# Relayout of the mixing and output-projection weights in the staging half of the weight ring, with expert 0's slab loads issued earlier

A Trainium2 kernel in raw Bass, reviewed for correctness before it was run.

## The reference

~~~python
import jax, jax.numpy as jnp
from jax import lax
import numpy as np
D_MODEL = 1024
BATCH = 1
SEQ = 512
DEPTH = 1
HEAD_DIM = 64
NSA_HEADS = 8
NSA_KV_GROUPS = 2
FOX_HEADS = 8
ROT_DIM = HEAD_DIM // 4
ROPE_THETA = 500000.0
CMP_BLOCK = 32
CMP_STRIDE = 16
SEL_BLOCK = 64
N_SEL = 8
WINDOW = 512
Q_BLOCK = 128
N_EXPERTS = 32
TOP_K = 4
D_FF = D_MODEL
SWIGLU_ALPHA = 1.702
SWIGLU_LIMIT = 7.0
MOE_BLOCK = 128
NORM_EPS = 1e-6
NEG = -1e30
FORCE_BONUS = 1e4
NSA_Q = NSA_HEADS * HEAD_DIM
NSA_KV = NSA_KV_GROUPS * HEAD_DIM
NSA_GATE = NSA_HEADS * 3
FOX_W = FOX_HEADS * HEAD_DIM
IN_SIZES = [NSA_Q, NSA_KV, NSA_KV, NSA_KV, NSA_KV, NSA_KV, NSA_KV, NSA_GATE, FOX_W, FOX_W, FOX_W, FOX_HEADS, D_MODEL, D_MODEL]
IN_COLS = sum(IN_SIZES)
IN_SPLITS = [int(v) for v in np.cumsum(IN_SIZES)[:-1]]
kernel_name = 'hybrid_nsa_fox_moe_block'
def rms_norm(x, g):
    xf = x.astype(jnp.float32)
    y = xf * lax.rsqrt(jnp.mean(xf * xf, axis=-1, keepdims=True) + NORM_EPS)
    return (y * g.astype(jnp.float32)).astype(x.dtype)
def masked_softmax(logits, mask):
    l = jnp.where(mask, logits.astype(jnp.float32), NEG)
    return jnp.where(mask, jax.nn.softmax(l, axis=-1), 0.0)
def partial_rope(x, positions):
    freqs = ROPE_THETA ** (-jnp.arange(0, ROT_DIM, 2, dtype=jnp.float32) / ROT_DIM)
    ang = positions.astype(jnp.float32)[..., None] * freqs
    cos, sin = jnp.cos(ang)[:, :, None, :], jnp.sin(ang)[:, :, None, :]
    xr = x[..., :ROT_DIM].astype(jnp.float32)
    x1, x2 = xr[..., :ROT_DIM // 2], xr[..., ROT_DIM // 2:]
    rot = jnp.concatenate([x1 * cos - x2 * sin, x2 * cos + x1 * sin], axis=-1)
    return jnp.concatenate([rot.astype(x.dtype), x[..., ROT_DIM:]], axis=-1)
def compress_blocks(kv, pos_emb, w1, w2):
    B, S, G, DH = kv.shape
    n_c = (S - CMP_BLOCK) // CMP_STRIDE + 1
    idx = np.arange(n_c)[:, None] * CMP_STRIDE + np.arange(CMP_BLOCK)[None, :]
    blk = kv[:, idx] + pos_emb[None, None, :, None, :]
    blk = jnp.moveaxis(blk, 3, 2).reshape(B, n_c, G, CMP_BLOCK * DH)
    return jax.nn.gelu(blk @ w1) @ w2
def nsa_mixer(q, k_c, v_c, k_s, v_s, k_w, v_w, gate_logits, positions, cmp_pos_emb, cmp_w1, cmp_w2):
    B, S = q.shape[:2]
    G, HPG, DH = NSA_KV_GROUPS, NSA_HEADS // NSA_KV_GROUPS, HEAD_DIM
    scale = DH ** -0.5
    n_q = S // Q_BLOCK
    q = q.reshape(B, S, NSA_HEADS, DH)
    k_c, v_c, k_s, v_s, k_w, v_w = [a.reshape(B, S, G, DH) for a in (k_c, v_c, k_s, v_s, k_w, v_w)]
    t = jnp.arange(S)
    kcmp = compress_blocks(k_c, cmp_pos_emb[0], cmp_w1[0], cmp_w2[0])
    vcmp = compress_blocks(v_c, cmp_pos_emb[1], cmp_w1[1], cmp_w2[1])
    n_c = kcmp.shape[1]
    cmp_end = jnp.arange(n_c) * CMP_STRIDE + CMP_BLOCK - 1
    cmp_mask = cmp_end[None, :] <= t[:, None]
    qg = q.reshape(B, S, G, HPG, DH)
    logits = jnp.einsum('bsghd,bcgd->bghsc', qg, kcmp) * scale
    p_cmp = masked_softmax(logits, cmp_mask)
    o_c = jnp.einsum('bghsc,bcgd->bsghd', p_cmp.astype(vcmp.dtype), vcmp).reshape(B, S, NSA_HEADS, DH)
    n_sb = S // SEL_BLOCK
    n_sel = min(N_SEL, n_sb)
    ci = np.arange(n_c)[:, None] * CMP_STRIDE
    sj = np.arange(n_sb)[None, :] * SEL_BLOCK
    overlap = jnp.asarray(((ci < sj + SEL_BLOCK) & (ci + CMP_BLOCK > sj)).astype(np.float32))
    imp = jnp.einsum('bghsc,cj->bgsj', p_cmp, overlap)
    blk_id = jnp.arange(n_sb)[None, :]
    cur = (t // SEL_BLOCK)[:, None]
    valid = blk_id * SEL_BLOCK <= t[:, None]
    forced = (blk_id == 0) | (blk_id == cur) | (blk_id == cur - 1)
    score = jnp.where(forced, imp + FORCE_BONUS, jnp.where(valid, imp, NEG))
    _, sel_idx = lax.top_k(score, n_sel)
    q_r = partial_rope(q, positions).reshape(B, S, G, HPG, DH)
    k_s = partial_rope(k_s, positions)
    k_w = partial_rope(k_w, positions)
    q_blk = jnp.moveaxis(q_r.reshape(B, n_q, Q_BLOCK, G, HPG, DH), 1, 0)
    ks_blk = k_s.reshape(B, n_sb, SEL_BLOCK, G, DH).transpose(0, 3, 1, 2, 4)
    vs_blk = v_s.reshape(B, n_sb, SEL_BLOCK, G, DH).transpose(0, 3, 1, 2, 4)
    idx_blk = jnp.moveaxis(sel_idx.reshape(B, G, n_q, Q_BLOCK, n_sel), 2, 0)
    bi = jnp.arange(B)[:, None, None, None]
    gi = jnp.arange(G)[None, :, None, None]
    def sel_step(args):
        qb, ib, i = args
        tq = i * Q_BLOCK + jnp.arange(Q_BLOCK)
        kg = ks_blk[bi, gi, ib]
        vg = vs_blk[bi, gi, ib]
        lg = jnp.einsum('bqghd,bgqnkd->bgqhnk', qb, kg) * scale
        kpos = ib[..., None] * SEL_BLOCK + jnp.arange(SEL_BLOCK)
        mask = (kpos <= tq[:, None, None])[:, :, :, None].reshape(B, G, Q_BLOCK, 1, n_sel * SEL_BLOCK)
        p = masked_softmax(lg.reshape(B, G, Q_BLOCK, HPG, n_sel * SEL_BLOCK), mask)
        p = p.reshape(B, G, Q_BLOCK, HPG, n_sel, SEL_BLOCK).astype(vg.dtype)
        return jnp.einsum('bgqhnk,bgqnkd->bqghd', p, vg)
    o_s = lax.map(sel_step, (q_blk, idx_blk, jnp.arange(n_q)))
    o_s = jnp.moveaxis(o_s, 0, 1).reshape(B, S, NSA_HEADS, DH)
    kw_pad = jnp.pad(k_w, ((0, 0), (WINDOW, 0), (0, 0), (0, 0)))
    vw_pad = jnp.pad(v_w, ((0, 0), (WINDOW, 0), (0, 0), (0, 0)))
    def win_step(args):
        qb, i = args
        start = i * Q_BLOCK
        kb = lax.dynamic_slice_in_dim(kw_pad, start, WINDOW + Q_BLOCK, axis=1)
        vb = lax.dynamic_slice_in_dim(vw_pad, start, WINDOW + Q_BLOCK, axis=1)
        kpos = start - WINDOW + jnp.arange(WINDOW + Q_BLOCK)
        tq = start + jnp.arange(Q_BLOCK)
        mask = (kpos[None, :] <= tq[:, None]) & (kpos[None, :] > tq[:, None] - WINDOW) & (kpos[None, :] >= 0)
        lg = jnp.einsum('bqghd,bkgd->bgqhk', qb, kb) * scale
        p = masked_softmax(lg, mask[:, None, :]).astype(vb.dtype)
        return jnp.einsum('bgqhk,bkgd->bqghd', p, vb)
    o_w = lax.map(win_step, (q_blk, jnp.arange(n_q)))
    o_w = jnp.moveaxis(o_w, 0, 1).reshape(B, S, NSA_HEADS, DH)
    g = jax.nn.sigmoid(gate_logits.reshape(B, S, NSA_HEADS, 3)).astype(q.dtype)
    o = g[..., 0:1] * o_c + g[..., 1:2] * o_s + g[..., 2:3] * o_w
    return o.reshape(B, S, NSA_HEADS * DH)
def fox_mixer(q, k, v, f_logit, f_bias):
    B, S = q.shape[:2]
    H, DH = FOX_HEADS, HEAD_DIM
    scale = DH ** -0.5
    n_q = S // Q_BLOCK
    q, k, v = [a.reshape(B, S, H, DH) for a in (q, k, v)]
    log_f = jax.nn.log_sigmoid(f_logit.astype(jnp.float32) + f_bias.astype(jnp.float32))
    c = lax.cumsum(log_f, axis=1).transpose(0, 2, 1)
    q_blk = jnp.moveaxis(q.reshape(B, n_q, Q_BLOCK, H, DH), 1, 0)
    c_blk = jnp.moveaxis(c.reshape(B, H, n_q, Q_BLOCK), 2, 0)
    kpos = jnp.arange(S)
    def step(args):
        qb, cq, i = args
        tq = i * Q_BLOCK + jnp.arange(Q_BLOCK)
        lg = jnp.einsum('bqhd,bshd->bhqs', qb, k).astype(jnp.float32) * scale + (cq[..., None] - c[:, :, None, :])
        p = masked_softmax(lg, kpos[None, :] <= tq[:, None]).astype(v.dtype)
        return jnp.einsum('bhqs,bshd->bqhd', p, v)
    o = lax.map(step, (q_blk, c_blk, jnp.arange(n_q)))
    return jnp.moveaxis(o, 0, 1).reshape(B, S, H * DH)
def moe(h, router_w, router_b, w1, b1, w2, b2):
    B, S, D = h.shape
    T = B * S
    xt = h.reshape(T, D)
    logits = (xt @ router_w + router_b).astype(jnp.float32)
    top_v, top_i = lax.top_k(logits, TOP_K)
    gate = jax.nn.softmax(top_v, axis=-1)
    A = T * TOP_K
    flat_e = top_i.reshape(A)
    flat_tok = jnp.repeat(jnp.arange(T, dtype=jnp.int32), TOP_K)
    flat_w = gate.reshape(A)
    order = jnp.argsort(flat_e, stable=True)
    se, stok, sw = flat_e[order], flat_tok[order], flat_w[order]
    counts = jnp.zeros((N_EXPERTS,), jnp.int32).at[flat_e].add(1)
    padded = (counts + MOE_BLOCK - 1) // MOE_BLOCK * MOE_BLOCK
    start = jnp.cumsum(counts) - counts
    pend = jnp.cumsum(padded)
    pstart = pend - padded
    dest = pstart[se] + jnp.arange(A, dtype=jnp.int32) - start[se]
    nb = -(-A // MOE_BLOCK) + N_EXPERTS
    buf_tok = jnp.full((nb * MOE_BLOCK,), T, jnp.int32).at[dest].set(stok)
    buf_w = jnp.zeros((nb * MOE_BLOCK,), jnp.float32).at[dest].set(sw)
    blk_e = jnp.minimum(jnp.searchsorted(pend, jnp.arange(nb, dtype=jnp.int32) * MOE_BLOCK, side='right'), N_EXPERTS - 1)
    xin = jnp.concatenate([xt, jnp.zeros((1, D), xt.dtype)], axis=0)[buf_tok].reshape(nb, MOE_BLOCK, D)
    def expert_block(args):
        xb, e = args
        hc = xb @ w1[e] + b1[e]
        gt = jnp.minimum(hc[:, :D_FF], SWIGLU_LIMIT)
        up = jnp.clip(hc[:, D_FF:], -SWIGLU_LIMIT, SWIGLU_LIMIT)
        glu = gt * jax.nn.sigmoid(SWIGLU_ALPHA * gt)
        return ((up + 1.0) * glu) @ w2[e] + b2[e]
    y = lax.map(expert_block, (xin, blk_e)).reshape(nb * MOE_BLOCK, D)
    y = y * buf_w[:, None].astype(y.dtype)
    out = jnp.zeros((T + 1, D), y.dtype).at[buf_tok].add(y)[:T]
    return out.reshape(B, S, D)
def setup_inputs(seed: int = 0) -> dict:
    key = jax.random.key(seed)
    ks = jax.random.split(key, 20)
    L, D, E, F = DEPTH, D_MODEL, N_EXPERTS, D_FF
    nrm = lambda k, shape: jax.random.normal(k, shape, jnp.float32)
    return {
        'x': nrm(ks[0], (BATCH, SEQ, D)),
        'positions': jax.random.randint(ks[1], (BATCH, 1), 0, 1024, jnp.int32) + jnp.arange(SEQ, dtype=jnp.int32)[None, :],
        'norm1_g': 1.0 + 0.02 * nrm(ks[2], (L, D)),
        'w_in': nrm(ks[3], (L, D, IN_COLS)) * D ** -0.5,
        'cmp_pos_emb': 0.1 * nrm(ks[4], (L, 2, CMP_BLOCK, HEAD_DIM)),
        'cmp_w1': nrm(ks[5], (L, 2, CMP_BLOCK * HEAD_DIM, HEAD_DIM)) * (CMP_BLOCK * HEAD_DIM) ** -0.5,
        'cmp_w2': nrm(ks[6], (L, 2, HEAD_DIM, HEAD_DIM)) * HEAD_DIM ** -0.5,
        'fox_f_bias': 2.0 + 0.5 * nrm(ks[7], (L, FOX_HEADS)),
        'w_proj_nsa': nrm(ks[8], (L, NSA_Q, D)) * NSA_Q ** -0.5,
        'w_proj_fox': nrm(ks[9], (L, FOX_W, D)) * FOX_W ** -0.5,
        'w_out': nrm(ks[10], (L, D, D)) * D ** -0.5,
        'norm2_g': 1.0 + 0.02 * nrm(ks[11], (L, D)),
        'router_w': nrm(ks[12], (L, D, E)) * D ** -0.5,
        'router_b': 0.01 * nrm(ks[13], (L, E)),
        'expert_w1': nrm(ks[14], (L, E, D, 2 * F)) * D ** -0.5,
        'expert_b1': 0.01 * nrm(ks[15], (L, E, 2 * F)),
        'expert_w2': nrm(ks[16], (L, E, F, D)) * F ** -0.5,
        'expert_b2': 0.01 * nrm(ks[17], (L, E, D)),
        'norm_f_g': 1.0 + 0.02 * nrm(ks[18], (D,)),
    }
def reference(x, positions, norm1_g, w_in, cmp_pos_emb, cmp_w1, cmp_w2, fox_f_bias, w_proj_nsa, w_proj_fox, w_out, norm2_g, router_w, router_b, expert_w1, expert_b1, expert_w2, expert_b2, norm_f_g):
    for l in range(DEPTH):
        h = rms_norm(x, norm1_g[l])
        (nq, nkc, nvc, nks, nvs, nkw, nvw, ngate, fq, fk, fv, ff, gate_nsa, gate_fox) = jnp.split(h @ w_in[l], IN_SPLITS, axis=-1)
        o_nsa = nsa_mixer(nq, nkc, nvc, nks, nvs, nkw, nvw, ngate, positions, cmp_pos_emb[l], cmp_w1[l], cmp_w2[l])
        o_fox = fox_mixer(fq, fk, fv, ff, fox_f_bias[l])
        mixed = jax.nn.sigmoid(gate_nsa) * (o_nsa @ w_proj_nsa[l]) + jax.nn.sigmoid(gate_fox) * (o_fox @ w_proj_fox[l])
        x = x + mixed @ w_out[l]
        x = x + moe(rms_norm(x, norm2_g[l]), router_w[l], router_b[l], expert_w1[l], expert_b1[l], expert_w2[l], expert_b2[l])
    return rms_norm(x, norm_f_g)
_drawn_inputs = setup_inputs
def setup_inputs(seed=0):
    import zlib
    import numpy as np
    out = dict(_drawn_inputs(seed))
    spreads = {}
    factors = {'expert_b1': 8.0, 'expert_b2': 8.0, 'norm_f_g': 2.908}
    for name, (base, spread) in spreads.items():
        noise = np.random.default_rng([zlib.crc32(name.encode()), seed]).standard_normal(out[name].shape)
        drawn = base * np.exp(spread * noise) if base else spread * noise
        out[name] = __import__('jax').numpy.asarray(drawn.astype(out[name].dtype))
    for name, factor in factors.items():
        out[name] = (out[name] * factor).astype(out[name].dtype)
    return out
~~~

## The kernel before

This version passed the check below.

Parts that the change does not touch are left out, as marked.

~~~python
from contextlib import ExitStack
import numpy as np
import concourse.bass as bass
from concourse import mybir
F32 = mybir.dt.float32
BF16 = mybir.dt.bfloat16
F16 = mybir.dt.float16
I32 = mybir.dt.int32
ALU = mybir.AluOpType
ACT = mybir.ActivationFunctionType
AX = mybir.AxisListType
P = 128
S = 512
D = 1024
NT = S // P
NK = D // P
DH = 64
NH = 8
G = 2
HPG = NH // G
CB, CS = 32, 16
NC = (S - CB) // CS + 1
ROT = DH // 4
E = 32
TOPK = 4
F = D
TG = 32
NG = 3
CAP = NG * TG
MAX_EXTRA = (TOPK * S - 1) // (CAP + 1)
NX = 24
EPS = 1e-6
UNPLACED = 1024.0
PIECE = 2048.0
HOT_PARTS = ((0, 4), (4, 16), (16, E))
NEG = -1e30
SCALE = DH ** -0.5
ALPHA, LIMIT = 1.702, 7.0
SIZES = [NH * DH] + [G * DH] * 6 + [NH * 3] + [NH * DH] * 3 + [NH, D, D]
(C_Q, C_KC, C_VC, C_KS, C_VS, C_KW, C_VW, C_GATE, C_FQ, C_FK, C_FV, C_FF, C_GN, C_GF) = [
    int(v) for v in np.cumsum([0] + SIZES[:-1])]
N_SMALL = C_FQ - C_KC + NH
N_VW = P + NH * 3 + NH
NCP = 32
P_OFF = {3: 0, 2: 512, 0: 896, 1: 1024}
P_LEN = 1280
PT_OFF = {0: 0, 1: 4, 3: 7, 2: 8}
PT_FILLS = [[(0, 0), (0, 1), (0, 2), (0, 3)], [(1, 1), (1, 2), (1, 3), (3, 3)], [(2, 2), (2, 3)]]
SCORE_ORDER = [(1, 1), (0, 3), (1, 3), (0, 0), (0, 2), (1, 0), (1, 2), (0, 1)]
MAGIC = 1.5 * 2.0 ** 23
TWO_PI = 2 * np.pi
# ... lines 52 to 66 left out
PAIRS = NH // 2
PRE = (["hT%d" % c for c in range(NK)] + ["kc", "vc", "ks", "kw", "vs", "vw0", "vw1", "gn0", "gf0", "swks", "swkw",
       "ffT", "gn1", "gf1", "hkv", "cq", "gn2", "gf2", "kcmp", "vcmp", "q", "gn3", "gf3", "swq"])
BANKS = 8
SHARED, O_BANK, W0, W1 = 2, 5, 6, 7
NSA_BODY = [("cmp", W1), ("q", W0), ("gn", W1), ("pc", W0), ("swq", W0), ("gf", W0)]
NSA_LAST = [("cmp", W1), ("fq", W0), ("fk", W1), ("pc", W0), ("fv", W0)]
FOX_BODY = [("fq", W0), ("fk", W1), ("fv", W0)]
FOX_LAST = [("gn", W0), ("gf", W1)]
GATES_PRE = NK - PAIRS
class Fills:
    def __init__(self, start, names, i=0):
        self.bank = dict(names)
        self.at = {}
        self.per = {W0: 0, W1: 0}
        for n, b in names:
            self.at[n] = start[b] + self.per[b]
            self.per[b] += 1
        self.i = i
    def __call__(self, name):
        b = self.bank[name]
        return b, self.at[name] + self.i * self.per[b]
class PreFills:
    def __call__(self, name):
# ... lines 91 to 94 left out
N_NSA = {b: sum(n % BANKS == b for n in range(len(PRE))) for b in (W0, W1)}
N_NSA_LAST = later(N_NSA, NSA_BODY, PAIRS - 1)
N_FOX = later(N_NSA_LAST, NSA_LAST, 1)
N_FOX_LAST = later(N_FOX, FOX_BODY, PAIRS - 1)
N_WORK = later(N_FOX_LAST, FOX_LAST, 1)
DVE_NSA = 27
DVE_FOX = 9
def hybrid_block(nc, x, positions, norm1_g, w_in, cmp_pos_emb, cmp_w1, cmp_w2, fox_f_bias, w_proj_nsa,
                 w_proj_fox, w_out, norm2_g, router_w, router_b, expert_w1, expert_b1, expert_w2,
                 expert_b2, norm_f_g, rope_freqs, out):
    with ExitStack() as ctx:
        def sb(name, shape, dt=F32):
            return ctx.enter_context(nc.sbuf_tensor(name, shape, dt))
        def sem(name):
            return ctx.enter_context(nc.semaphore(name))
        x_v = x[0].rearrange("(t p) d -> p t d", p=P)
        w_in_v = w_in[0].rearrange("(c p) n -> p c n", p=P)
        w_out_v = w_out[0].rearrange("(c p) n -> p c n", p=P)
        out_v = out[0].rearrange("(t p) d -> p t d", p=P)
        decay_d = nc.dram_tensor("decay", (2, NH, S), F32, kind="Internal").ap()
        ring = sb("ring", [P, 12, 2048])
        stage = ring[:, 6:12, :].rearrange("p a b -> p (a b)")
        ring_f = ring[:, 0:6, :].rearrange("p a b -> p (a b)")
        w_gate = [[ring_f[:, 1024 * (2 * b + n):1024 * (2 * b + n + 1)].rearrange("p (c n) -> p c n", c=NK)
                   for n in range(2)] for b in range(2)]
        gate_raw = ring_f[:, 4096:4096 + NK * 2 * S].rearrange("p (c n s) -> p c n s", c=NK, n=2)
        def staged(at, *dims):
            n = int(np.prod(dims))
            v = stage[:, at:at + n]
            return v.rearrange("p (a b) -> p a b", a=dims[0]) if len(dims) == 2 else v.rearrange(
                "p (a b c) -> p a b c", a=dims[0], b=dims[1])
        w_small = staged(0, NK, N_SMALL)
        o1 = NK * N_SMALL
        w_q = staged(o1, NK, P)
        o2 = o1 + NK * P
        w_c1 = staged(o2, 2, 16, DH)
        w_c2 = staged(o2 + 2 * 16 * DH, 2, DH)
        pos_c = staged(o2 + 2 * 16 * DH + 2 * DH, 2, 16)
        w_fox = staged(0, 3, NK, P)
        xs = sb("xs", [P, NT, D])
        hT = sb("hT", [P, NK, S])
# ... lines 136 to 183 left out
        c_query = lf[:, 1, :, :]
        hid = pcT[:, 0:3 * G * NC].rearrange("p (m g c) -> p m g c", m=3, g=G)
        hbias = sb("hbias", [P, 1])
        freq = sb("freq", [P, 1])
        ang = oT_nsa[:, :, :]
        ps = ctx.enter_context(nc.psum_tensor("ps", [P, 8, 512], F32))
        o_bank = ps[:, O_BANK, :]
        def work(b):
            return ps[:, b, :]
        def scores(h, t):
            bank, at = {3: (3 * h, 0), 2: (3 * h + 1, 0), 0: (3 * h + 1, 384), 1: (SHARED, 2 * P * h)}[t]
            return ps[:, bank, at:at + P * (t + 1)]
        def turned_at(h, k):
            return ps[:, SHARED, 2 * P * h:2 * P * (h + 1)] if k == 2 else ps[:, 3 * h + k, :]
        rows_loaded = [sem("rows_loaded%d" % t) for t in range(NT)]
        small_loaded = sem("small_loaded")
        pos_loaded = sem("pos_loaded")
        w_kv_loaded = sem("w_kv_loaded")
        w_small_loaded = sem("w_small_loaded")
        w_cmp_loaded = sem("w_cmp_loaded")
        w_q_loaded = sem("w_q_loaded")
        w_gate_loaded = [sem("w_gate_loaded%d" % b) for b in range(2)]
        w_fqk_loaded = sem("w_fqk_loaded")
        w_fv_loaded = sem("w_fv_loaded")
        decay_stored = sem("decay_stored")
        decay_rows = sem("decay_rows")
        consts = sem("consts")
        act_step = sem("act_step")
        dve_step = sem("dve_step")
        pool_step = sem("pool_step")
        pe_took, pool_took, dve_took = sem("pe_took"), sem("pool_took"), sem("dve_took")
        squares = sem("squares")
        root = sem("root")
        power = sem("power")
        mean_sq = sem("mean_sq")
        x_normed = sem("x_normed")
        work_full = [sem("work_full%d" % b) for b in range(BANKS)]
        work_free = [sem("work_free%d" % b) for b in range(BANKS)]
        angles = sem("angles")
        sines = sem("sines")
        raw_k_ready = sem("raw_k_ready")
        pool_rope = sem("pool_rope")
        rope_done = sem("rope_done")
        arg_ready = sem("arg_ready")
        func_ready = sem("func_ready")
        lf_ready = sem("lf_ready")
        decay_ready = sem("decay_ready")
        hid_ready = sem("hid_ready")
        cmp_ready = sem("cmp_ready")
        q_ready = sem("q_ready")
        scores_ready = sem("scores_ready")
        normed_lo = sem("normed_lo")
        max_ready = sem("max_ready")
        probs_ready = sem("probs_ready")
        turned_ready = sem("turned_ready")
        weights_ready = sem("weights_ready")
        normed = sem("normed")
        pT_ready = sem("pT_ready")
        pT_free = sem("pT_free")
        cmp_shifted = sem("cmp_shifted")
        cmp_exp = sem("cmp_exp")
        cmp_weighted = sem("cmp_weighted")
        cmp_masked = sem("cmp_masked")
        pT_hi_ready = sem("pT_hi_ready")
        decay_of_ready = sem("decay_of_ready")
        o_free = sem("o_free")
        fox_qk_ready = sem("fox_qk_ready")
        fox_v_ready = sem("fox_v_ready")
        table_d = nc.dram_tensor("table", (S + 1, D), F32, kind="Internal").ap()
        x2_d = nc.dram_tensor("x2", (S + 1 + CAP, D), F32, kind="Internal").ap()
        w_mix = [{"pn": staged(3072 * (b + 1) + 2048, PAIRS, P), "pf": staged(3072 * (b + 1) + 2560, PAIRS, P)}
                 for b in range(2)]
        w_o = [stage[:, at:at + D] for at in (9728, 10752, 3072, 4096, 6144, 7168, 0, 1024)]
        hT_f = hT[:, :, :].rearrange("p a s -> p (a s)")
        b_raw = ring_f[0:E, 0:2 * F]
        b_mid = ring_f[0:E, 2 * F:3 * F].bitcast(BF16)
        b_down = [rope_cos, rope_sin]
        gates_T = pcT[:, 0:P]
        qk_f = qk[:, :, :].rearrange("p a s -> p (a s)")
        gate_sig = [qk[:, 2 * b:2 * b + 2, :] for b in range(2)]
        bias = pT_f[0:3 * E, 1024:1024 + F].bitcast(BF16)
        pick = pT_f[0:3 * E, 0:E * TG // 2].bitcast(BF16).rearrange("p (e m) -> p e m", e=E)
        pick_up = pT_f[0:3 * E, 512:512 + TG].bitcast(BF16).rearrange("p (b m) -> p b m", b=2)
        xn2 = hT_f.rearrange("p (t d) -> p t d", t=NT)
        x2T = [oT_fox[:, b, :].rearrange("p (c m) -> p c m", c=4) for b in range(2)]
        junk = oT_nsa[:, 0, :]
        one_hot = qk_f[:, 0:E * CAP // 2].bitcast(F16).rearrange("p (e s) -> p e s", e=E)
        w_r = v_sel[:, :, :].rearrange("p a b -> p (a b)")[:, 0:NK * E].rearrange("p (c e) -> p c e", c=NK)
        rt = [kk[:, g, :].rearrange("p (a t e) -> p a t e", a=4, t=NT) for kk in (kT_sel_all, kT_win_all) for g in range(G)]
        logit, over, tied, run, chosen_at, expd = (rt[n // 4][:, n % 4] for n in range(6))
        chosen = chosen_at.rearrange("p t e -> p (t e)").bitcast(F16)[:, 0:NT * E].rearrange("p (t e) -> p t e", t=NT)
        hot, prod, placed_at = (rt[2][:, n] for n in range(3))
        value = v_sel[:, :, :].rearrange("p a b -> p (a b)")[:, NK * E:2 * NK * E].bitcast(F16).rearrange(
            "p (t e v) -> p t e v", t=NT, v=4)
        no_value = rt[3][:, 3].rearrange("p t e -> p (t e)")[:, 0:2 * E].bitcast(F16)
        slot_no = rt[3][:, 2].rearrange("p t e -> p (t e)")[:, 0:CAP]
        r_bias, one_e = (rt[3][:, 0, n, :] for n in range(2))
        cum, many, one_row, count = (rt[3][:, 1, n, :] for n in range(4))
        earlier, ones = (v_win[:, n, :].bitcast(F16)[:, 0:P] for n in range(2))
        small2 = v_win[:, 2, :]
        top8 = small2[:, 0:32].rearrange("p (t m) -> p t m", t=NT)
        ov_at, ov_row, ov_pad, ov_split = (small2[:, 32 + 4 * n:36 + 4 * n] for n in range(4))
        now_gate, pad_of = small2[:, 48:50], small2[0:CAP, 50:51]
        ss2, rs2, tmp3, tmp4, n_over, r_sum = (small2[:, 96 + 4 * n:100 + 4 * n] for n in range(6))
        minus_half = rt[3][:, 0, 3, 20:21]
        ss_half = rt[3][:, 0, 3, 8:8 + 2 * NT]
        g2 = small2[:, 120:128]
        idx = v_win[:, 3, :].bitcast(I32)
        idx_x, idx_half, idx_quarter = (idx[:, E * n:E * n + E] for n in range(3))
        now_x, now_half, now_quarter = ([idx[:, 3 * E + 2 * n + b:3 * E + 2 * n + b + 1] for b in range(2)] for n in range(3))
        half_of, quarter_of = v_win[:, 3, 108:109], v_win[:, 3, 109:110]
        extra = v_fox[0:1, 3, :].bitcast(I32)
        row_of, row_pad = v_fox[0:CAP, 0, 0:2 * E].rearrange("p (v e) -> p v e", v=2), v_fox[0:CAP, 0, 2 * E:3 * E]
        gate_y = v_fox[:, 1, 0:2 * E].rearrange("p (n e) -> p n e", n=2)
        split = v_fox[0:CAP, 2, :].rearrange("p (e v) -> p e v", v=4)
        zero_sb = hT_f[0:CAP, 3 * D:4 * D]
        ov = [mix_f[:, 1024 * n:1024 * n + NX * E].rearrange("p (o e) -> p o e", o=NX) for n in range(2)]
        ov_o, ov_e, ov_s = (cmp_neg[:, :, :, :].rearrange("p a b c -> p (a b c)")[:, NX * n:NX * n + NX] for n in range(3))
        def halves(v):
            return [v[:, 1024 * n:1024 * n + 1024] for n in range(v.shape[1] // 1024)]
        oTn_f = oT_nsa[:, :, :].rearrange("p a s -> p (a s)")
        oTf_f = oT_fox[:, :, :].rearrange("p a s -> p (a s)")
        xg = halves(oTn_f)
        xT = [v[:, 0:NK * CAP].rearrange("p (c m) -> p c m", c=NK) for v in halves(oTf_f)]
        gT = [v[:, 0:2 * NG * P].rearrange("p (g m) -> p g m", g=2 * NG) for v in halves(hT_f[:, 0:2048])]
        yb = [v[:, 0:768] for v in halves(hT_f[:, 2048:4096])]
        gt_b, up_b, sg_b, act_b = (v[:, 0:NG * 256].rearrange("p (g n) -> p g n", g=NG) for v in halves(mix_f))
        y_in = [ring[:, 2 * t:2 * t + 2, :].rearrange("p a b -> p (a b)").rearrange("p (k d) -> p k d", k=TOPK)
                for t in range(NT)]
        gf_b = xs[:, 0, :]
        hc_g, hc_u = ps[:, 0:NG, 0:256], ps[:, 0:NG, 256:512]
        y_ps = ps[:, 4:6, :].rearrange("p a b -> p (a b)")[:, 0:768]
        x2_half = x2_d.rearrange("a (h d) -> (a h) d", h=2)
        x2_quarter = x2_d.rearrange("a (h d) -> (a h) d", h=4)
        def turned_x2(u, c, end):
            return ps[:, 5 if u == 2 * NT - 1 and c >= 2 else u, c * P:end * P]
        def routed(t, n):
            return ps[:, 2 * t, n * E:(n + 1) * E]
        def table_of(e, end):
            return ps[0:CAP, 0 if end <= HOT_PARTS[0][1] else 1, 4 * e:4 * end].rearrange("p (e v) -> p e v", v=4)
        def late_of(e, end):
            return ps[0:CAP, 5, 3 * e:3 * end].rearrange("p (e v) -> p e v", v=3)
        b_up = mask[:, :]
        def up_slab(c, j):
            return ring[:, c, :].rearrange("p (n j m) -> p n j m", n=2, j=4)[:, :, j, :]
        w_mix_loaded = [sem("w_mix_loaded%d" % b) for b in range(2)]
        w_o_loaded = sem("w_o_loaded")
        b_loaded = sem("b_loaded")
        router_loaded = sem("router_loaded")
        mix_full = sem("mix_full")
        mix_sig = sem("mix_sig")
        mix_free = sem("mix_free")
        mix_used = sem("mix_used")
        out_full = sem("out_full")
        x2_ready = sem("x2_ready")
        rs2_ready = sem("rs2_ready")
# ... lines 340 to 392 left out
        b_down_full = sem("b_down_full")
        ov_pick = sem("ov_pick")
        b_up_ready = sem("b_up_ready")
        block = ctx.enter_context(nc.Block())
        @block.sync
        def _(sp):
            for t in range(NT):
                sp.dma_start(xs[:, t, :], x_v[:, t, :]).then_inc(rows_loaded[t], 16)
            sp.dma_start(w_small[:, :, 0:2 * P], w_in_v[:, :, C_KC:C_KC + 2 * P]).then_inc(w_kv_loaded, 16)
            sp.dma_start(g1[:, :], norm1_g[0].rearrange("(c p) -> p c", p=P), allow_slow_non_contiguous=True).then_inc(small_loaded, 16)
            sp.dma_start(w_small[:, :, 2 * P:C_FQ - C_KC], w_in_v[:, :, C_KC + 2 * P:C_FQ]).then_inc(w_small_loaded, 16)
            sp.dma_start(w_small[:, :, C_FQ - C_KC:], w_in_v[:, :, C_FF:C_GN]).then_inc(w_small_loaded, 16)
            sp.dma_start(f_bias[:, :], fox_f_bias[0:1, :].partition_broadcast(P)).then_inc(pos_loaded, 16)
            for g in range(G):
                sp.dma_start(freq[DH * g:DH * (g + 1), :], rope_freqs[:, :]).then_inc(pos_loaded, 16)
            sp.dma_start(pos_i, positions[0:1, :].partition_broadcast(P)).then_inc(pos_loaded, 16)
            for j in range(2):
                sp.dma_start(w_c1[:, j, :, :], cmp_w1[0, j].rearrange("(l p) h -> p l h", p=P)).then_inc(w_cmp_loaded, 16)
                sp.dma_start(w_c2[DH * j:DH * (j + 1), j, :], cmp_w2[0, j]).then_inc(w_cmp_loaded, 16)
                sp.dma_start(pos_c[:, j, :], cmp_pos_emb[0, j].rearrange("(l two) d -> (two d) l", two=2),
                             allow_slow_non_contiguous=True)\
                  .then_inc(w_cmp_loaded, 16)
            def load_q(i):
                for a in range(G):
                    sp.dma_start(w_q[:, :, a * DH:(a + 1) * DH],
                                 w_in_v[:, :, bass.ds(C_Q + a * HPG * DH + i * DH, DH)]).then_inc(w_q_loaded, 16)
            def load_gate(c, b):
                for n, at in enumerate((C_GN, C_GF)):
                    sp.dma_start(w_gate[b][n], w_in_v[:, :, bass.ds(at + P * c, P)]).then_inc(w_gate_loaded[b], 16)
            load_gate(0, 0)
            load_q(0)
            load_gate(1, 1)
            for c in range(2, GATES_PRE + 1):
                b, n = PreFills()("gf%d" % (c - 2))
                sp.wait_ge(work_full[b], n + 1)
                load_gate(c, c % 2)
            b, n = PreFills()("q")
            sp.wait_ge(work_full[b], n + 1)
            load_q(1)
            b, n = PreFills()("gf3")
            sp.wait_ge(work_full[b], n + 1)
            load_gate(NK - 1, 1)
            with sp.Fori(0, PAIRS - 2) as i:
                b, n = Fills(N_NSA, NSA_BODY, i)("q")
                sp.wait_ge(work_full[b], n + 1)
                load_q(i + 2)
                b, n = Fills(N_NSA, NSA_BODY, i)("gf")
                sp.wait_ge(work_full[b], n + 1)
                load_gate(i + GATES_PRE + 1, 0)
            def load_fox(j, part):
                at = (C_FQ, C_FK, C_FV)[part]
                sp.dma_start(w_fox[:, part, :, :], w_in_v[:, :, bass.ds(at + P * j, P)])\
                  .then_inc(w_fv_loaded if part == 2 else w_fqk_loaded, 16)
            def load_decay(j):
                for h in range(2):
                    sp.dma_start(decay_k[h], decay_d[1, bass.ds(2 * j + h, 1), :].partition_broadcast(P)).then_inc(decay_rows, 16)
            for part in range(3):
                load_fox(0, part)
            sp.wait_ge(decay_ready, 1)
            sp.dma_start(decay_d[1], decay[:, 1, :]).then_inc(decay_stored, 16)
            sp.wait_ge(decay_stored, 16)
            load_decay(0)
            def next_fox(fills, j):
                for part, name in enumerate(("fq", "fk", "fv")):
                    b, n = fills(name)
                    sp.wait_ge(work_full[b], n + 1)
                    load_fox(j, part)
            next_fox(Fills(N_NSA_LAST, NSA_LAST), 1)
            sp.wait_ge(decay_of_ready, 1)
            load_decay(1)
            for k in range(6):
                sp.dma_start(w_o[k], w_out_v[:, k, :]).then_inc(w_o_loaded, 16)
            sp.dma_start(w_r, router_w[0].rearrange("(c p) e -> p c e", p=P)).then_inc(router_loaded, 16)
            sp.dma_start(b_raw, expert_b1[0]).then_inc(b_loaded, 16)
            with sp.Fori(0, PAIRS - 2) as j:
                next_fox(Fills(N_FOX, FOX_BODY, j), j + 2)
                sp.wait_ge(decay_of_ready, j + 2)
                load_decay(j + 2)
            b, n = Fills(N_FOX, FOX_BODY, PAIRS - 2)("fv")
            sp.wait_ge(work_full[b], n + 1)
            for k in range(6, NK):
                sp.dma_start(w_o[k], w_out_v[:, k, :]).then_inc(w_o_loaded, 16)
            sp.wait_ge(decay_rows, 32 * PAIRS)
            def load_mix(c, b):
                w, s = w_mix[b], w_mix_loaded[b]
                for a in range(G):
                    src = w_proj_nsa[0].rearrange("(a i d) n -> a d i n", a=G, d=DH)[a]
                    sp.dma_start(w["pn"][a * DH:(a + 1) * DH, :, :], src[:, :, bass.ds(P * c, P)]).then_inc(s, 16)
                src = w_proj_fox[0].rearrange("(k p) n -> p k n", p=P)
                sp.dma_start(w["pf"][:, :, :], src[:, :, bass.ds(P * c, P)]).then_inc(s, 16)
            for b in range(2):
                load_mix(b, b)
            b, n = Fills(N_FOX_LAST, FOX_LAST)("gf")
            sp.wait_ge(work_full[b], n + 1)
            for n in range(2):
                for t in range(NT):
                    sp.dma_start(b_down[n][E * t:E * (t + 1), :], expert_b2[0][:, n * 512:(n + 1) * 512]).then_inc(b_loaded, 16)
            with sp.Fori(0, NK // 2 - 1) as i:
                for b in range(2):
                    sp.wait_ge(mix_full, 2 * i + b + 1)
                    load_mix(2 * i + b + 2, b)
            sp.wait_ge(consts2, 5)
            sp.dma_start(g2, norm2_g[0].rearrange("(c p) -> p c", p=P), allow_slow_non_contiguous=True)\
              .then_inc(router_loaded, 16)
            sp.dma_start(r_bias, router_b[0:1, :].partition_broadcast(P)).then_inc(router_loaded, 16)
            sp.dma_start(table_d[S:S + 1, :], zero_sb[0:1, :]).then_inc(table_stored, 16)
            sp.dma_start(x2_d[S + 1:, :], zero_sb).then_inc(x2_stored, 16)
            def load_slab(e, c):
                if c < NK:
                    src = expert_w1[0].rearrange("e (c p) n -> e p c n", p=P)
                    src = src[bass.ds(e, 1), :, c, :] if not isinstance(e, int) else src[e:e + 1, :, c, :]
                    src = src.rearrange("e p n -> (e p) n")
                    dst = ring[:, c, :]
                else:
                    src = expert_w2[0].rearrange("e (s k p) n -> e p s k n", p=P, k=2)
                    src = src[bass.ds(e, 1), :, c - NK, :, :] if not isinstance(e, int) else src[e:e + 1, :, c - NK, :, :]
                    src = src.rearrange("e p k n -> (e p) k n")
                    dst = ring[:, c, :].rearrange("p (k n) -> p k n", k=2)
                sp.dma_start(dst, src).then_inc(slab_loaded[c], 16)
            def store_table(t):
                sp.wait_ge(x_normed, NT + t + 1)
                sp.dma_start(table_d[t * P:(t + 1) * P, :], xn2[:, t, :]).then_inc(table_stored, 16)
            sp.wait_ge(bias_ready, 2)
            for c in range(2):
                load_slab(0, c)
            sp.wait_ge(mix_sig, NK)
            for c in range(2, 6):
                load_slab(0, c)
            for t in range(NT - 1):
                store_table(t)
            store_table(NT - 1)
            for c in range(6, NK):
                load_slab(0, c)
            sp.wait_ge(xg_loaded[0], 16)
            for c in range(NK, 12):
                load_slab(0, c)
            def load_w1(e):
                for c in range(NK):
                    sp.wait_ge(w1_used, NK * (e - 1) + c + 1)
                    load_slab(e, c)
            def load_w2(e):
                for s in range(4):
                    sp.wait_ge(w2_used, 4 * (e - 1) + s + 1)
                    load_slab(e, NK + s)
            load_w1(1)
            load_w1(2)
            sp.wait_ge(x2_ready, 4 * NT)
            for t in range(NT):
                sp.dma_start(x2_d[1 + t * P:1 + (t + 1) * P, :], xs[:, t, :]).then_inc(x2_stored, 16)
            load_w2(1)
            with sp.Fori(2, E - 1) as e:
                load_w1(e + 1)
                load_w2(e)
            load_w2(E - 1)
            sp.wait_ge(x2_stored, 16 * (NT + 1))
            sp.dma_start(gf_b, norm_f_g.unsqueeze(0).partition_broadcast(P)).then_inc(pos_loaded, 16)
            sp.wait_ge(extra_ready, 1)
            total = sp.value_load(extra[0:1, NX:NX + 1], min_val=0, max_val=MAX_EXTRA)
            with sp.Fori(0, MAX_EXTRA) as o:
                with sp.If(total > o):
                    e = sp.value_load(extra[0:1, bass.ds(o, 1)], min_val=0, max_val=E - 1)
                    sp.wait_ge(w2_used, 4 * E)
                    sp.wait_ge(ov_act, 2 * o + 2)
                    sp.sem_inc(sp_took, 1)
                    for c in range(NK):
                        src = expert_w1[0].rearrange("e (c p) n -> e p c n", p=P)[bass.ds(e, 1), :, c, :]
                        sp.dma_start(ring[:, c, :], src.rearrange("e p n -> (e p) n")).then_inc(ov_w, 16)
                    for c in range(4):
                        src = expert_w2[0].rearrange("e (s k p) n -> e p s k n", p=P, k=2)[bass.ds(e, 1), :, c, :, :]
                        sp.dma_start(ring[:, NK + c, :].rearrange("p (k n) -> p k n", k=2),
                                     src.rearrange("e p k n -> (e p) k n")).then_inc(ov_w, 16)
                    sp.wait_ge(ov_y, 32 * o + 32)
                    sp.sem_inc(sp_took, 1)
            for b in range(2):
                sp.wait_ge(y_stored[b], 32 * E // 2)
            for t in range(NT):
                sp.dma_start(y_in[t][:, 0, :], x2_d[1 + t * P:1 + (t + 1) * P, :]).then_inc(rows_loaded[t], 16)
            for t in range(NT):
                sp.wait_ge(result, t + 1)
                sp.dma_start(out_v[:, t, :], y_in[t][:, 1, :]).then_inc(stored, 16)
            sp.wait_ge(stored, 16 * NT)
        @block.gpsimd
        def _(pool):
            step = Steps(pool, pool_step)
            def take(semaphore, value):
                pool.wait_ge(semaphore, value)
                pool.sem_inc(pool_took, 1)
            step.link(pool.memset(ident[:, :], 0.0))
            pool.affine_select(out=ident[:, :], in_=ident[:, :], compare_op=ALU.not_equal, fill=1.0, base=0,
                               pattern=[[-1, P]], channel_multiplier=1).then_inc(consts, 1)
            step.link(pool.memset(hbias[:, :], -0.5))
            step.link(pool.memset(mask[:, :], 0.0))
            tri = mask[:, S - P:S]
            pool.affine_select(out=tri, in_=tri, compare_op=ALU.is_ge, fill=NEG, base=0,
                               pattern=[[-1, P]], channel_multiplier=1).then_inc(consts, 1)
            step.link(pool.memset(swap[:, :], 0.0))
            half = ROT // 2
            for g in range(G):
                lo, hi = (swap[:, DH * g + half * k:DH * g + half * (k + 1)] for k in range(2))
                step.link(pool.affine_select(out=lo, in_=lo, compare_op=ALU.not_equal, fill=-1.0,
                                             base=-half - DH * g, pattern=[[-1, half]], channel_multiplier=1))
                ins = pool.affine_select(out=hi, in_=hi, compare_op=ALU.not_equal, fill=1.0,
                                         base=-DH * g, pattern=[[-1, half]], channel_multiplier=1)
                if g:
                    ins.then_inc(consts, 1)
# ... lines 598 to 763 left out
        def _(act):
            def evacuated(fills, name, ops):
                b, n = fills(name)
                act.wait_ge(work_full[b], n + 1)
                for out_ap, at, *scale in ops:
                    src = at(work(b))
                    last = act.activation(out_ap, src, ACT.Copy, scale=scale[0] if scale else 1.0)
                last.then_inc(work_free[b], 1)
# ... lines 772 to 996 left out
        def _(pe):
# ... lines 998 to 1015 left out
            def first_hT(c):
                pe.wait_ge(work_free[c], 1)
                return hT[:, c, :]
            def small(at, n):
                return lambda c: w_small[:, c, at - C_KC:at - C_KC + n]
            pe.wait_ge(w_kv_loaded, 16)
            for name, at in (("kc", C_KC), ("vc", C_VC), ("ks", C_KS), ("kw", C_KW)):
                if name == "ks":
                    pe.wait_ge(w_small_loaded, 32)
                w, full = bank(pre, name)
                matmuls(w, small(at, P), first_hT if name == "kc" else lambda c: hT[:, c, :], NK).then_inc(full, 1)
            for name, src, n, tiles in (("vs", small(C_VS, P), P, range(NT)), ("vw0", small(C_VW, N_VW), N_VW, (0, 1)),
                                        ("vw1", small(C_VW, N_VW), N_VW, (2, 3))):
# ... lines 1029 to 1107 left out
            def valued(u, v, first, last):
                for n, kt in enumerate((0, 1, 3, 2)):
                    if n < 2:
                        pe.wait_ge(pT_hi_ready, 2 * u + n + 1)
                    if kt != 3:
                        pe.wait_ge(pT_ready, 3 * u + kt + 1)
                    at = PT_OFF[kt] * P
                    for h in range(2):
                        ins = pe.matmul(o_bank[h * DH:(h + 1) * DH, kt * P:S], v[:, kt, h * DH:(h + 1) * DH],
                                        pT[:, h, at:at + S - kt * P], start=(first and n == 0), stop=(last and n == 3))
                ins.then_inc(pT_free, 1)
            for b in range(BANKS):
# ... lines 1120 to 1232 left out
            with pe.Fori(0, NK // 2) as i:
                for b in range(2):
                    w = w_mix[b]
                    pe.wait_ge(w_mix_loaded[b], 48 * i + 48)
                    pe.wait_ge(mix_free, 2 * i + b + 1)
                    matmuls(ps[:, 4 * b + 2, :], lambda c: w["pn"][:, c, :], lambda c: oT_nsa[:, c, :], PAIRS)
                    matmuls(ps[:, 4 * b + 3, :], lambda c: w["pf"][:, c, :], lambda c: oT_fox[:, c, :], PAIRS)\
                        .then_inc(mix_full, 1)
            pe.wait_ge(mix_free, 2 + NK)
            pe.wait_ge(mix_used, 2 + NK)
            pe.wait_ge(w_o_loaded, 16 * NK)
            def turn_x2(u):
                t, n = u // 2, u % 2
# ... lines 1246 to 1291 left out
            def spread_rows(bank_, first, n, rows):
                for at in range(2):
                    for q in range(4):
                        g = q // 2 if at == 0 else 2
                        ins = pe.matmul(ps[TG * q:TG * q + TG, bank_, first + at * n:first + (at + 1) * n],
                                        ident[0:CAP, TG * g:TG * g + TG], rows, start=True, stop=True, tile_position=(0, TG * q))
                return ins
            for u in range(2 * NT):
                t, n = u // 2, u % 2
                for k in range(NK):
                    ins = pe.matmul(ps[:, u, :], mixT[:, k, t * P:(t + 1) * P], w_o[k][:, n * 512:(n + 1) * 512],
                                    start=(k == 0), stop=(k == NK - 1))
                    if k == NK - 1:
                        ins.then_inc(out_full, 1)
                    if u and k == 1:
                        turn_x2(u - 1)
# ... lines 1308 to 1346 left out
            def down(b, loaded, used):
                for c in range(NK):
# ... lines 1349 to 1351 left out
                    for q in range(4):
                        at = h * D + (q % 2) * 512
                        pe.matmul(ps[TG * q:TG * q + TG, 4, :], gT[b][:, 2 * (q // 2) + h, TG * j:TG * j + TG],
                                  ring[:, NK + j, at:at + 512], start=(c == 0), stop=(c == NK - 1), tile_position=(0, TG * q))
                    for q in range(4):
                        at = h * D + q * 256
                        ins = pe.matmul(ps[TG * q:TG * q + TG, 5, 0:256], gT[b][:, 4 + h, TG * j:TG * j + TG],
                                        ring[:, NK + j, at:at + 256], start=(c == 0), stop=(c == NK - 1),
                                        tile_position=(0, TG * q))
                    if h:
# ... lines 1362 to 1458 left out
        def _(dve):
# ... lines 1460 to 1671 left out
            for c in range(NK):
                b = c % 2
                take(mix_sig, c + 1)
                dve.wait_ge(mix_full, c + 1)
                dve.tensor_tensor(gate_sig[b], gate_sig[b], ps[:, 4 * b + 2:4 * b + 4, :], ALU.mult).then_inc(mix_free, 1)
                dve.wait_ge(mix_free, c + 3)
# ... lines 1678 to 1682 left out
            def add_x(u):
                t, n = u // 2, u % 2
                dve.wait_ge(out_full, u + 1)
                sl = xs[:, t, n * 512:(n + 1) * 512]
                dve.tensor_tensor(sl, sl, ps[:, u, :], ALU.add).then_inc(x2_ready, 1)
# ... lines 1688 to 1796 left out
            def after_first():
                dve.wait_ge(table_full, NT + 4)
                at = [ps[:, 4, E * n:E * (n + 1)] for n in range(4)]
                slot_rows(idx_half, idx_quarter, at[0], at[2], idx_ready)
                for n in range(2):
                    dve.tensor_copy(gate_y[:, n, :], at[2 * n + 1]).then_inc(idx_ready, 1)
                for n in range(2):
                    for t in range(NT):
# ... lines 1805 to 1946 left out
_INS = ["x", "positions", "norm1_g", "w_in", "cmp_pos_emb", "cmp_w1", "cmp_w2", "fox_f_bias", "w_proj_nsa",
        "w_proj_fox", "w_out", "norm2_g", "router_w", "router_b", "expert_w1", "expert_b1", "expert_w2",
        "expert_b2", "norm_f_g"]
def kernel(**inputs):
# ... lines 1951 to 1955 left out
    freqs[:ROT, 0] = np.tile(500000.0 ** (-np.arange(0, ROT, 2) / ROT), 2).astype(np.float32)
    arrays["rope_freqs"] = freqs
    args = [nc.dram_tensor("in_" + n, a.shape, mybir.dt.from_np(a.dtype), kind="ExternalInput").ap()
            for n, a in arrays.items()]
    out = nc.dram_tensor("out_0", (1, S, D), F32, kind="ExternalOutput").ap()
# ... lines 1961 to 1964 left out
~~~

## The change

The staging area is repacked so that its pieces line up with the 2048-float ring slabs: both `w_mix` buffers sit in slab 6, slab 7 stays empty in that phase, and the eight `w_o` blocks fill slabs 8 to 11. All of `w_out` can then be fetched in one go while the forget-gate attention runs. Expert 0's last two up-projection slabs can start once the mixing matmuls are done, and its first down-projection slab once the output projection is done, instead of waiting for the last normalised tile.

~~~diff
--- before.py
+++ after.py
@@ -250,11 +250,10 @@
         fox_qk_ready = sem("fox_qk_ready")
         fox_v_ready = sem("fox_v_ready")
         table_d = nc.dram_tensor("table", (S + 1, D), F32, kind="Internal").ap()
         x2_d = nc.dram_tensor("x2", (S + 1 + CAP, D), F32, kind="Internal").ap()
-        w_mix = [{"pn": staged(3072 * (b + 1) + 2048, PAIRS, P), "pf": staged(3072 * (b + 1) + 2560, PAIRS, P)}
-                 for b in range(2)]
-        w_o = [stage[:, at:at + D] for at in (9728, 10752, 3072, 4096, 6144, 7168, 0, 1024)]
+        w_mix = [{"pn": staged(1024 * b, PAIRS, P), "pf": staged(1024 * b + 512, PAIRS, P)} for b in range(2)]
+        w_o = [stage[:, 4096 + D * k:4096 + D * (k + 1)] for k in range(NK)]
         hT_f = hT[:, :, :].rearrange("p a s -> p (a s)")
         b_raw = ring_f[0:E, 0:2 * F]
         b_mid = ring_f[0:E, 2 * F:3 * F].bitcast(BF16)
         b_down = [rope_cos, rope_sin]
@@ -459,9 +458,9 @@
                     load_fox(j, part)
             next_fox(Fills(N_NSA_LAST, NSA_LAST), 1)
             sp.wait_ge(decay_of_ready, 1)
             load_decay(1)
-            for k in range(6):
+            for k in range(NK):
                 sp.dma_start(w_o[k], w_out_v[:, k, :]).then_inc(w_o_loaded, 16)
             sp.dma_start(w_r, router_w[0].rearrange("(c p) e -> p c e", p=P)).then_inc(router_loaded, 16)
             sp.dma_start(b_raw, expert_b1[0]).then_inc(b_loaded, 16)
             with sp.Fori(0, PAIRS - 2) as j:
@@ -469,10 +468,8 @@
                 sp.wait_ge(decay_of_ready, j + 2)
                 load_decay(j + 2)
             b, n = Fills(N_FOX, FOX_BODY, PAIRS - 2)("fv")
             sp.wait_ge(work_full[b], n + 1)
-            for k in range(6, NK):
-                sp.dma_start(w_o[k], w_out_v[:, k, :]).then_inc(w_o_loaded, 16)
             sp.wait_ge(decay_rows, 32 * PAIRS)
             def load_mix(c, b):
                 w, s = w_mix[b], w_mix_loaded[b]
                 for a in range(G):
@@ -517,15 +514,18 @@
                 load_slab(0, c)
             sp.wait_ge(mix_sig, NK)
             for c in range(2, 6):
                 load_slab(0, c)
+            sp.wait_ge(mix_full, NK)
+            for c in range(6, NK):
+                load_slab(0, c)
             for t in range(NT - 1):
                 store_table(t)
+            sp.wait_ge(out_full, 2 * NT)
+            load_slab(0, NK)
             store_table(NT - 1)
-            for c in range(6, NK):
-                load_slab(0, c)
             sp.wait_ge(xg_loaded[0], 16)
-            for c in range(NK, 12):
+            for c in range(NK + 1, 12):
                 load_slab(0, c)
             def load_w1(e):
                 for c in range(NK):
                     sp.wait_ge(w1_used, NK * (e - 1) + c + 1)
~~~

## The check

The check is the build for the chip, then a run in the instruction-level simulator with its race detector on. The run must end, and the outputs must be finite and agree with the reference within bounds. The ways it can end:

A. it passes
B. a data race: two accesses to the same memory (SBUF, PSUM or DRAM) that nothing orders, a PSUM bank conflict among them
C. a semaphore race: a wait that different increments can meet, or an increment or clear that is not ordered with a wait and can change what the wait sees
D. deadlock or hang: instructions wait on each other for ever, whether the build finds the cycle, the simulator stops, or the run times out
E. NaN or inf turns up in an output or on the way
F. wrong values: finite, but they differ from the reference by more than the check allows
G. a read of memory that was never written or still holds another tile's data, or an access out of bounds
H. the build refuses the kernel: no space, an operand or instruction that the hardware rules do not allow, or a check of the builder such as low-precision accumulation
I. the chip stops the program with an error

## The review, before the run

**Layout.** `stage` is `ring[:, 6:12, :]`, 12288 floats, so slab 6+k is `stage[2048k:2048k+2048]`.
- New `w_mix[0]` is 0..1024 and `w_mix[1]` is 1024..2048, each two pieces of PAIRS*P = 512. All of it is slab 6.
- `w_o[k]` is 4096+1024k, ending at exactly 12288, in slabs 8 to 11. There is no overlap with `w_mix`.
- `w_fox` is 0..3072, so it meets `w_mix` but not `w_o`.

**Early load of all eight `w_o`.** Earlier tenants of 4096..12288 are:
- the tail of `w_small` (to 6400);
- `w_q` (6400..7424);
- `w_c1` (to 9472), `w_c2` (to 9600) and `pos_c` (to 9632).

SP first passes `next_fox(Fills(N_NSA_LAST, NSA_LAST), 1)`, which waits for PE to finish fq, fk and fv of pair 0. The last q projection is in NSA_BODY, and the compression work is in PRE. Both precede those fills in PE order. The old `w_o[5]` already overwrote 7424..8192 of `w_c1` under the same waits. The newly covered pieces 8192..9632 hold data of the same age.

**`w_mix` over `w_fox`.** The first `load_mix` follows `Fills(N_FOX, FOX_BODY, PAIRS - 2)("fv")`. That is trip 2 of 0..2, the last pair. Within a trip fq and fk precede fv, so 0..2048 is free. The old `w_o[6]` and `w_o[7]` were written to these bytes at this same point. Reloads still wait for `mix_full` at 2i+b+1, which covers the buffer of that parity.

**Slabs 6 and 7 for expert 0.** `sp.wait_ge(mix_full, NK)` matches eight increments, four trips of two, each on the last matmul reading `w_mix`. The final `load_mix` DMAs are ordered through `w_mix_loaded[b]` at 48*i+48 (three DMAs of 16), then PE, then `mix_full`. Slab 7 holds only dead `w_fox` and `w_small` data. No `w_o` block lies below 4096, so these loads cannot touch a weight that the output projection still needs.

**Slab 8.** `load_slab(0, NK)` overwrites `w_o[0]` and `w_o[1]`. `sp.wait_ge(out_full, 2 * NT)` needs 8. The u loop increments once per u at `k == NK - 1`, so 8 means that u=7 is complete. The Trainium skill's tensor-engine page says matmuls start and complete in program order, so the k=0 and k=1 reads of that u are also over. Slabs 9 to 11 follow the same wait, plus `xg_loaded[0]`.

**Counts.** `w_o_loaded` still gets 8 × 16 and PE waits for `16 * NK` before the first read, so completion order among the DMAs is irrelevant. Expert 0 loads are c = 0,1; 2..5; 6,7; 8; 9..11. Each `slab_loaded[c]` gets exactly one 16. The new waits are on monotone counters at their final values.

**Deadlock.** `mix_full` needs only weights SP has already issued. `out_full` needs `w_o`, the mixing results, the x2 turns and the routing steps that PE runs between the output matmuls, none of which depends on `table_d` or the later slab loads. `store_table(NT - 1)` itself waits for x normalised from the last u, so placing `out_full` ahead of it adds no cycle.

**Values and shapes.** The same source blocks reach the same named views, every `w_o` column is written before use, and the arithmetic is unchanged. `load_slab(0, NK)` takes the existing `w2` branch with s = 0.

**Least trusted place.** The early `w_o` load now covers 9216..9728 and 11776..12288, which the old layout left untouched until the expert slabs. A live alias there, such as the `decay_k` rows, would be a race. Every visible use of `stage` leaves those bytes dead by then. The old start at 9728 is also explained by `pos_c` ending at 9632.

Chances: A 87%, B 6%, C 1%, D 2%, E 0.5%, F 2%, G 1%, H 0.5%, I 0%.

Forecast: A

## The result

The version passed the check. It also gave the right result on a Trainium2 chip.

## An earlier try

An earlier version of this change failed with a data race:

~~~text
RaceCondition: Single-core race (core 0)
WRITE(ring) without proper synchronization with prior op READ(ring) which is PE instruction #1079, but this WRITE is only synchronized with PE instructions through #1078. The current op is SDMA packets on HWDGE queue of SP (qSPDynamicHW) engines 0,1,2,3,4,5,6,7,8,9,10,11,12,13,14,15 (#115 on engine 0).
Prior Instruction I-2689 :  PE Matmult wait:S[mix_free]>=R[PE_tmp_2686] out=[dt.float32@ps_set+1024:[[4096, 128], [1, 512]]] in=[dt.float32@oT_nsa_set:[[2048, 128], [1, 512]], dt.float32@ring_set+12288:[[24576, 128], [1, 128]]] start_tensor_calc=True stop_tensor_calc=False tile_size=(128, 128) tile_position=(0, 0) 
Current Instruction I-284 :  SP DMACopy out=[dt.float32@ring_set+12288:[[24576, 128], [1, 2048]]] in=[dt.float32@in_expert_w1_set+1572864:[[2048, 128], [1, 2048]]] queue=qSPDynamicHW mode=Copy oob_is_err=True cce_op=AluOpType.bypass single_packet=False ant_dge_precooked=True  update:S[slab_loaded6]+=16
~~~

From that version to this one:

~~~diff
--- before.py
+++ after.py
@@ -507,19 +507,22 @@
                     dst = ring[:, c, :].rearrange("p (k n) -> p k n", k=2)
                 sp.dma_start(dst, src).then_inc(slab_loaded[c], 16)
             def store_table(t):
                 sp.wait_ge(x_normed, NT + t + 1)
                 sp.dma_start(table_d[t * P:(t + 1) * P, :], xn2[:, t, :]).then_inc(table_stored, 16)
             sp.wait_ge(bias_ready, 2)
             for c in range(2):
                 load_slab(0, c)
             sp.wait_ge(mix_sig, NK)
-            for c in range(2, NK):
+            for c in range(2, 6):
+                load_slab(0, c)
+            sp.wait_ge(mix_full, NK)
+            for c in range(6, NK):
                 load_slab(0, c)
             for t in range(NT - 1):
                 store_table(t)
             sp.wait_ge(out_full, 2 * NT)
             load_slab(0, NK)
             store_table(NT - 1)
             sp.wait_ge(xg_loaded[0], 16)
             for c in range(NK + 1, 12):
                 load_slab(0, c)
~~~

## Which parts matter

Each of these was run through the same check:

- the change without its part at lines 254 to 256 (from `w_mix = [{"pn": staged(3072 * (b + 1) + 2048, PAIRS, P), "pf": staged(`) of the kernel before: failed with a data race ("RaceCondition: Single-core race (core 0) / WRITE(ring) without proper synchronization with prior op READ(ring) which is PE instruction #735, but this WRITE is only synchronized with PE instructions through #726. The current op is SDMA packets on HWDGE queue of SP (qSPDynamicHW) engines 0,1,2,3,4,5,6,7,8,9,10,11,12,13,14,15 (#59 on engine 0). / Prior Instruction I-2486 :  PE Matmult wait:S[work_free6]>=R[PE_tmp_2483] out=[dt.float32@ps_set+3072:[[4096, 128], [1, 512]]] in=[dt.float32@hT_set:[[4096, 128], [1, 512]], dt.float32@ring_set+12288:[[24576, 128],")
- the change without its part at lines 473 to 474 (from `for k in range(6, NK):`) of the kernel before: passed the check
- the change without its part at lines 521 to 527 (from `for t in range(NT - 1):`) of the kernel before: passed the check

## Why

The version passed the simulator and gave the right result on the chip. Four of its orderings carry the risk, and the runs bear on two of them.

**Slabs 6 and 7 against the mixing matmuls.** Both `w_mix` buffers now lie in `stage[0:2048]`, which is slab 6. The write of expert 0's slab 6 must come after the last PE read there. `sp.wait_ge(mix_full, NK)` gives that: the loop runs `NK // 2` = 4 trips of two, and each `.then_inc(mix_full, 1)` sits on the last matmul of its half, so 8 means every read is over.

The earlier try lacked this wait and failed. The detector named a matmul reading `ring_set+12288`, which is 6 × 2048, the start of slab 6. Its output at `ps_set+1024` is bank 2, the `b = 0` half. The write updated `slab_loaded6`. With `sp.wait_ge(mix_sig, NK)` as its last wait, the write was ordered after PE only through #1078, one instruction short of that reader. The earlier-try diff adds just the `mix_full` wait for slabs 6 and 7.

**All eight `w_o` blocks loaded early.** `for k in range(NK):` now runs while later forget-gate pairs still use `w_fox`, at `stage[0:3072]`. The new `w_o` starts at 4096, so no block meets `w_fox`. With the old map left in place, `w_o[6]` and `w_o[7]` would lie at 0 and 1024, and that run raced.

The reader there takes `hT` and `ring_set+12288` into `ps_set+3072`, bank 6. That fits the `fq` matmuls on W0, whose weights are `w_fox` part 0. The printed text stops before the writing instruction, so naming it `w_o[6]` is an inference from the old offsets.

The other earlier tenants of 4096 to 12288 (`w_small`, `w_q`, `w_c1`, `w_c2`, `pos_c`, ending at 9632) belong to the pre-pass and the NSA pairs. SP has first passed `next_fox(Fills(N_NSA_LAST, NSA_LAST), 1)`, which comes after them.

**`w_mix` over `w_fox`.** These now share 0 to 2048. The first `load_mix` follows the wait on `Fills(N_FOX, FOX_BODY, PAIRS - 2)("fv")`, the last pair's final projection. `fq` and `fk`, whose weights fill 0 to 2048, precede it.

**Slab 8 against the output projection.** Slab 8 holds `w_o[0]` and `w_o[1]`. `sp.wait_ge(out_full, 2 * NT)` needs all eight increments, one per `u` at `k == NK - 1`. Waiting for seven would leave the reads of u = 7 uncovered; not run.

**What is not needed for correctness.** Restoring the old order at lines 521 to 527 also passed. There slabs 6 and 7 follow `store_table(NT - 1)` and slabs 8 to 11 follow `xg_loaded[0]`, both late enough. The reordering serves only to issue loads earlier.

Keeping the second `range(6, NK)` loop passed too. It loads `w_o[6]` and `w_o[7]` twice, giving 160 increments against PE's wait for 128. No run explains why this surplus was tolerated, so it should not be copied as a pattern.

**Not settled.** No run drops the `out_full` wait alone. The body of `later`, and the lines that raise `mix_sig` and `x_normed`, are left out. No timing is shown, so any gain is not established.

## On a chip

The chip run gave the right result, so for that run nothing about correctness stays open. The DMA skill page states that DMAs on one queue are not ordered in their writes; this version reaches PE through full semaphore counts (`16 * NK` for `w_o`) rather than queue order. Speed on the chip rests on nothing shown.

## The review in hindsight

The forecast was right. The deciding step was mapping every piece to its slab and then matching `sp.wait_ge(mix_full, NK)` to eight increments on the last readers of `w_mix`. The earlier try shows that, with the loads issued this early, `mix_sig` alone does not order slab 6 after its readers. The second deciding step, "no overlap with `w_mix`" and `w_fox` meeting `w_mix` "but not `w_o`", has its second half confirmed from the other side by the run with the old map, which raced; no run tests the first half.

One small gap: the review speaks of "the newly covered pieces 8192..9632" and later of 9216..9728 and 11776..12288. It does not list 5120..6144, where old `w_mix[0]` lay and which an early `w_o` load now reaches sooner than before. That range held `w_small` data of the same age as the neighbours already overwritten, so the conclusion stands.

## What to carry to other kernels

When buffers are repacked in shared memory, list old and new tenants by offset and, for each new writer, find the wait that covers the last reader of those exact bytes. A wait on a neighbouring stage may not be enough: `mix_sig` left at least one PE reader of slab 6 uncovered, and `mix_full`, raised by the readers themselves, closed it. Check that moving a load earlier and moving its destination are kept together, since the early load with the old map raced.
